# A change to a kernel

A Trainium2 kernel in Tile for eight cores. Each change is traced through the code before it is run; then its result is given, and at the end why.

## The inputs

From the reference program:

~~~python
D_MODEL = 1024
BATCH = 1
SEQ = 1024
DEPTH = 1
N_BRANCHES = 4
MIX_W = D_MODEL // 4
N_GROUPS = 4
GROUP_W = MIX_W // N_GROUPS
POOL_WINDOWS = (2, 4, 8, 16)
SHORT_CONV_K = 3
CONFORMER_CONV_K = 31
CHUNK = 128
COL_POOL = 0
COL_SCONV = MIX_W
COL_CONF = 4 * MIX_W
COL_GMLP = 6 * MIX_W
COL_GATE = 8 * MIX_W
IN_COLS = COL_GATE + N_BRANCHES * D_MODEL
MEM_LEN = 256
N_XA_HEADS = 4
XA_HEAD_DIM = D_MODEL // N_XA_HEADS
N_EXPERTS = 16
N_EXPERT_GROUPS = 4
EXPERTS_PER_GROUP = N_EXPERTS // N_EXPERT_GROUPS
GROUP_SCORE_TOPK = 2
TOP_K = 2
D_EXPERT = D_MODEL // 4
ALPHA = (2 * DEPTH) ** 0.25
BETA = (8 * DEPTH) ** -0.25
LN_EPS = 1e-5
kernel_name = 'hybrid_gated_pool_conv_gmlp_xattn_grouped_moe'
~~~

## The kernel

This version passes the check below. Parts that the changes do not touch are left out, as marked.

~~~python
import numpy as np
from contextlib import ExitStack
import concourse.bass as bass
from concourse import mybir
from concourse.libnrt import PhysicalAddress, get_dma_mask_from_physical, logical_to_physical_core_id
from concourse.kernels.custom_comms.operand import DstId, remote_transfer
from concourse.replica_groups import get_hbm_peer
F32 = mybir.dt.float32
BF16 = mybir.dt.bfloat16
ACT = mybir.ActivationFunctionType
ALU = mybir.AluOpType
AX = mybir.AxisListType
POOL = mybir.EngineType.Pool
NCORES = 8
TOK = 128
D = 1024
HALO = 32
TH = TOK + HALO
TP = TH + TOK
NE = 16
CAP = 48
EPS = 1e-5
ALPHA = 2.0 ** 0.25
A2 = 2.0 * ALPHA
GROUPS = [list(range(8))]
def input_shard_spec():
    return {}
def _tables():
# ... lines 29 to 41 left out
    iota = np.tile(np.arange(CAP, dtype=np.float32) - 128.0, (128, 1))
    low = np.tile(np.tril(np.ones((4, 4), np.float32), -1).reshape(1, 16), (128, 1))
    ident = np.eye(128, dtype=np.float32)
# ... lines 45 to 48 left out
def _phys(lg, slot):
    return logical_to_physical_core_id(lg, slot, trn_type="TRN2")
def kernel(tc, ins, outs):
    nc = tc.nc
    out = outs[0]
    V = nc.vector
# ... lines 55 to 59 left out
    def wview(ap):
        return ap.rearrange("(k p) n -> p k n", p=128)
    def after(dma, dep):
        tc.add_manual_dep(dma.ins, dep.ins.name,
                          mybir.DependencyInfo(mybir.DependencyClass.Sync, mybir.DependencyReason.DATA),
                          reason="load order")
    def pair_send(cc, sem, dst, src):
        for arm in tc.SwitchCoreId([POOL], n=128):
            peer = get_hbm_peer(arm.pa)
            cc.remote_dma_fused([remote_transfer(dst_ids=[DstId(rid=peer.peer_routing_id, pnc=peer.peer_pid)],
                                                 dma_engine_mask=peer.peer_dma_mask, remote_sem=sem.sem, src=src, dst=dst)])
        cc.wait_inc(sem, 16, acquire=[dst])
# ... lines 72 to 83 left out
    ):
        def pst(shape, dt=F32):
            return ps.tile(shape, dt, tag="ps", name="ps")
        def pe_warm(n):
            p_ = pst([128, 512])
            for _ in range(n):
                nc.tensor.matmul(p_[:], lhsT=ident, rhs=cst[:, 0:512], start=True, stop=True)
        def pbk(n=512):
            return psb.tile([128, n], F32, tag="pb", name="pb")
        early = ExitStack()
        ep = early.enter_context(tc.sbuf_pool(name="early", bufs=1))
        es = early.enter_context(tc.sbuf_pool(name="esm", bufs=2))
        xo = ap.tile([128, D], BF16, name="xo")
        xh = ep.tile([HALO, D], BF16, name="xh")
        xp = ep.tile([128, D], BF16, name="xp")
        per = cp.tile([128, 35], F32, name="per")
        cst = cp.tile([128, 528 + CAP], BF16, name="cst")
        vr1 = cp.tile([68, 128], BF16, name="vr1")
        bgr = cp.tile([16, 128], BF16, name="bgr")
        vr2 = cp.tile([10, 128], BF16, name="vr2")
        vr3 = cp.tile([32, 128], BF16, name="vr3")
        ident, idhi, idlo, tri, iota = (cst[:, 0:128], cst[:, 128:256], cst[:, 256:384], cst[:, 384:512],
                                        cst[:, 512:512 + CAP])
        low = cst[:, 512 + CAP:528 + CAP]
        ws_in = cp.tile([128, 4, 128], BF16, name="ws_in")
        pw_in = cp.tile([128, 2, 64], BF16, name="pw_in")
        gmrow = cp.tile([1, 512], BF16, name="gmrow")
        memt = ep.tile([128, 2, D], BF16, name="memt")
        wk = ep.tile([128, 8, 128], BF16, name="wk")
        wv = ep.tile([128, 8, 128], BF16, name="wv")
        kvw = wview(ins["xa_wkv"][0])
        wout = wp.tile([128, 8, D], BF16, name="wout", tag="wout")
        wq = wp.tile([128, 8, D], BF16, name="wq", tag="wq")
        kv = ap.tile([128, 8, 512], BF16, name="kv")
        brP = ap.tile([128, 4, 2, 128], BF16, name="brP")
        mgR = ap.tile([128, 4, 128], BF16, name="mgR")
        l1b = cp.tile([128, 2, D], BF16, name="l1b")
        wbr = ep.tile([128, 4, 2, 512], BF16, name="wbr")
        def v128(ap_):
            return ap_.rearrange("(r c) -> r c", c=128)
        def load_in(c0, parts=1):
            t = ep.tile([128, 8, 512], BF16, name="w%d" % c0, tag="w%d" % c0)
            n = 8 // parts
            for q in range(parts):
                nc.sync.dma_start(out=t[:, q * n:q * n + n, :], in_=w_in[:, q * n:q * n + n, c0:c0 + 512])
            return t
        def load_gate(b, dep=None):
            t = ep.tile([128, 8, 512], BF16, name="wg%d" % b, tag=("wg0", "wg1", "w1024", "w1536")[b])
            d = nc.sync.dma_start(out=t[:], in_=w_in[:, :, bass.ds(half * 512 + (2048 + b * 1024), 512)])
            if dep is not None:
                after(d, dep)
            return t
        vpos = {"cf": 0, "sc": 62, "bg": 68, "cf_ln_g": 0, "cf_ln_b": 2, "pool_scale": 4, "gm_bs": 6,
                "ln1_g": 10, "ln1_b": 18, "ln2_g": 26, "ln2_b": 34}
        def vcol(nm, i):
            return vc2[:, vpos[nm] + i:vpos[nm] + i + 1]
        def scw(i):
            return vc1[:, 62 + i:63 + i]
        def rstd_of(mv, eps):
            ve = sp.tile([128, 1], F32, tag="ve", name="ve")
            V.tensor_scalar(ve[:], mv[:, 1:2], eps, None, ALU.add)
            rs = sp.tile([128, 1], F32, tag="rs", name="rs")
            nc.gpsimd.tensor_tensor(rs[:], ve[:], mhalf[:], ALU.pow)
            return rs
# ... lines 148 to 174 left out
        ones1 = cp.tile([1, 128], BF16, name="ones1")
        V.memset(ones1[:], 1.0)
        mhalf = cp.tile([128, 1], F32, name="mhalf")
        V.memset(mhalf[:], -0.5)
        bd = cp.tile([128, 2, 128], BF16, name="bd")
        V.memset(bd[:], 0.0)
        warm = cp.tile([1, 1], F32, name="warm")
        nc.scalar.activation(warm[:], mhalf[0:1, :], ACT.Gelu_apprx_tanh)
        vps = pst([128, 68], BF16)
        nc.tensor.transpose(vps[:], vr1[0:68, :], ident[:68, :68])
        cfb = cp.tile([128, 62], BF16, name="cfb")
        nc.scalar.copy(cfb[:], vps[:, 0:62])
        vc1 = cp.tile([128, 68], F32, name="vc1")
        V.tensor_copy(vc1[:], vps[:])
        xT = ap.tile([128, 8, TP], BF16, name="xT")
        V.tensor_scalar(xh[:], xh[:], per[:HALO, 34:35], None, ALU.mult)
        for k in range(0, 8, 4):
            p1 = pst([128, 4, TH], BF16)
            for j in range(4):
                nc.tensor.transpose(p1[:, j, HALO:TH], xo[:, bass.ts(k + j, 128)], ident)
            for j in range(4):
                nc.tensor.transpose(p1[:, j, 0:HALO], xh[:, bass.ts(k + j, 128)], ident[:HALO, :HALO])
            if k:
                nc.scalar.copy(xT[:, k:k + 4, 0:TH], p1[:])
            else:
                V.tensor_copy(xT[:, k:k + 4, 0:TH], p1[:])
        diag = ep.tile([128, 62, 128], BF16, name="diag")
        nc.gpsimd.tensor_tensor(diag[:, 36:62, :], ident.rearrange("p (o c) -> p o c", o=1).to_broadcast([128, 26, 128]),
                                cfb[:, 36:62].rearrange("p (k o) -> p k o", o=1).to_broadcast([128, 26, 128]), ALU.mult)
        for k in range(24):
            V.tensor_scalar(diag[:, k, :], ident, vc1[:, k:k + 1], None, ALU.mult)
        cc = cca.enter_context(tc.collective(replica_groups=GROUPS, shared_outs=[kv[:], brP[:], mgR[:]], sems=3))
        s_kv, s_br, s_mg = cc.sems
        last_mm = [None]
        def proj2(wt, c, n=TH):
            p_ = pst([128, 2, n])
            for h in range(2):
                for k in range(8):
                    last_mm[0] = nc.tensor.matmul(p_[:, h, :], lhsT=wt[:, k, c + h * 128:c + h * 128 + 128],
                                                  rhs=xT[:, k, TH - n:TH], start=k == 0, stop=k == 7)
            return p_
        pb = proj2(w_cf, 256)
        pa = proj2(w_cf, 0)
        th = ep.tile([128, 2, TH], F32, name="th")
        nc.scalar.activation(th[:], pb[:], ACT.Tanh, scale=0.5)
        z = ep.tile([128, 2, TH], BF16, name="z")
        V.scalar_tensor_tensor(z[:], th[:], 1.0, pa[:], ALU.add, ALU.mult)
        for k in range(24, 36):
            V.tensor_scalar(diag[:, k, :], ident, vc1[:, k:k + 1], None, ALU.mult)
        puv = pst([128, 512])
        for k in range(8):
            nc.tensor.matmul(puv[:], lhsT=xT[:, k, HALO:TH], rhs=w_gm[:, k, :], start=k == 0, stop=k == 7)
        uv = ep.tile([128, 512], F32, name="uv")
        nc.scalar.activation(uv[:], puv[:], ACT.Gelu_apprx_tanh)
        st2 = sp.tile([128, 6], F32, tag="st", name="st")
        mv2 = sp.tile([128, 2], F32, tag="mv", name="mv")
        V.bn_stats(st2[:], uv[:, 256:512])
        V.bn_aggr(mv2[:], st2[:])
        rs2 = rstd_of(mv2, EPS)
        pcv = pst([128, 256])
        for h in range(2):
            for k in range(31):
                nc.tensor.matmul(pcv[:, h * 128:(h + 1) * 128], lhsT=z[:, h, 2 + k:2 + k + 128],
                                 rhs=diag[:, k * 2 + h, :], start=k == 0, stop=k == 30)
        pgb = pst([128, 512])
        nc.tensor.matmul(pgb[:], lhsT=ones1[:], rhs=gmrow[:], start=True, stop=True)
        gmb = ep.tile([128, 512], F32, name="gmb")
        nc.scalar.copy(gmb[:], pgb[:])
        wsm = ep.tile([128, 4, 128], BF16, name="wsm")
        wsT = ep.tile([128, 4, 128], BF16, name="wsT")
        nc.gpsimd.affine_select(wsm[:], ws_in[:], pattern=[[0, 4], [-1, 128]], compare_op=ALU.is_ge, fill=0.0,
                                base=0, channel_multiplier=1)
        pw = pst([128, 4, 128], BF16)
# ... lines 248 to 252 left out
        vc2 = cp.tile([128, 42], F32, name="vc2")
        V.tensor_copy(vc2[:, 0:10], vps2[:])
        halfv = cp.tile([128, 4], F32, name="halfv")
# ... lines 256 to 258 left out
        hbg = cp.tile([128, 16], F32, name="hbg")
        V.tensor_scalar(hbg[:], vps3[:], 0.5, None, ALU.mult)
        vn = ep.tile([128, 256], F32, name="vn")
        vb = ep.tile([128, 256], BF16, name="vb")
# ... lines 263 to 267 left out
        after(nc.sync.dma_start(out=wk[:], in_=kvw[:, :, bass.ds(pid * 128, 128)]), got_s2)
        after(nc.sync.dma_start(out=wv[:], in_=kvw[:, :, bass.ds(pid * 128 + 1024, 128)]), got_s2)
        wgt.append(load_gate(1, got_s2))
        for nm in ("ln1_g", "ln1_b", "ln2_g", "ln2_b"):
            o = vpos[nm] - 10
            after(nc.sync.dma_start(out=vr3[o:o + 8, :], in_=v128(ins[nm][0])), got_s2)
        cg = ep.tile([128, 2, TH], F32, name="cg")
        nc.scalar.copy(cg[:], pcg[:])
        pp_ = pst([128, 8, 128], BF16)
        for k in range(8):
            nc.tensor.transpose(pp_[:, k, :], xp[:, bass.ts(k, 128)], ident)
        nc.scalar.copy(xT[:, :, TH:TP], pp_[:])
        brT = ep.tile([128, 4, 2, 128], BF16, name="brT")
        st = sp.tile([128, 6], F32, tag="st", name="st")
        mv = sp.tile([128, 2], F32, tag="mv", name="mv")
        V.bn_stats(st[:], pcv[:])
        V.bn_aggr(mv[:], st[:])
        rs = rstd_of(mv, 4.0 * EPS)
        cn = ep.tile([128, 256], BF16, name="cn")
        V.tensor_scalar(cn[:], pcv[:], mv[:, 0:1], rs[:], ALU.subtract, ALU.mult)
        pbg = proj2(w_s2, 0, 128)
        bg = ep.tile([128, 2, 128], F32, name="bg")
        nc.scalar.copy(bg[:], pbg[:])
        psv = pst([128, 256])
        for g in range(4):
            nc.tensor.matmul(psv[:, g * 64:(g + 1) * 64], lhsT=wsT[:, g, :], rhs=vb[:, g * 64:(g + 1) * 64],
                             start=True, stop=True)
        dt_ = ep.tile([128, 256], BF16, name="dt_")
        for g in range(4):
            s_ = slice(g * 64, (g + 1) * 64)
            V.scalar_tensor_tensor(dt_[:, s_], psv[:, s_], vcol("gm_bs", g), uv[:, s_], ALU.add, ALU.mult)
        pct = pst([128, 2, 128], BF16)
        for h in range(2):
            nc.tensor.transpose(pct[:, h, :], cn[:, h * 128:(h + 1) * 128], ident)
        for h in range(2):
            yh = es.tile([128, 128], F32, tag="yh", name="yh")
            tn = es.tile([128, 128], F32, tag="tn", name="tn")
            nc.scalar.activation(tn[:], pct[:, h, :], ACT.Tanh, scale=halfv[:, h:h + 1], bias=halfv[:, 2 + h:3 + h])
            V.tensor_scalar(yh[:], pct[:, h, :], halfv[:, h:h + 1], halfv[:, 2 + h:3 + h], ALU.mult, ALU.add)
            V.scalar_tensor_tensor(brT[:, 2, h, :], tn[:], 1.0, yh[:], ALU.add, ALU.mult)
        pxs = proj2(w_s1, 256)
        pz = proj2(w_s1, 0)
        wgt.append(load_gate(2, last_mm[0]))
        pdt = pst([128, 2, 128], BF16)
        for h in range(2):
            nc.tensor.transpose(pdt[:, h, :], dt_[:, h * 128:(h + 1) * 128], ident)
        cx = ep.tile([128, 2, TH], F32, name="cx")
        V.tensor_tensor(cx[:], cg[:], pxs[:], ALU.mult)
        zp = ep.tile([128, 2, TH], F32, name="zp")
# ... lines 317 to 321 left out
        acc = ep.tile([128, 2, 128], F32, name="acc")
# ... lines 323 to 327 left out
        s2 = ep.tile([128, 2, TH], F32, name="s2")
        s4 = ep.tile([128, 2, TH], F32, name="s4")
        s8 = ep.tile([128, TH], F32, name="s8")
        S = ep.tile([128, 2, 128], F32, name="S")
        pl = ep.tile([128, 2, 128], BF16, name="pl")
# ... lines 333 to 341 left out
        pa_ = pst([128, 2, 128])
# ... lines 343 to 345 left out
        def gate(b, mid=None):
            wg = wgt[b]
            gt = ep.tile([128, 4, 256], F32, name="gt%d" % b)
            gts.append(gt)
            for jj in range(0, 4, 2):
                pg = pst([128, 2, 256])
                for j in range(2):
                    c = (jj + j) * 128
                    for k in range(8):
                        mm = nc.tensor.matmul(pg[:, j, :], lhsT=wg[:, k, c:c + 128], rhs=xT[:, k, HALO:TP],
                                              start=k == 0, stop=k == 7)
                for j in range(2):
                    i = b * 4 + jj + j
                    nc.scalar.activation(gt[:, jj + j, :], pg[:, j, :], ACT.Tanh, scale=0.5, bias=hbg[:, i:i + 1])
                if mid is not None and jj == 0:
                    mid()
            return mm
        macc = [ep.tile([128, 4, 128], F32, name="macc%d" % s) for s in range(2)]
        mgO = ap.tile([128, 4, 128], BF16, name="mgO")
        mgP = ap.tile([128, 4, 128], BF16, name="mgP")
        def term(b, s, j0=0, nj=4):
# ... lines 367 to 374 left out
            if b == 0:
                V.scalar_tensor_tensor(macc[s][:, js], gsl, 1.0, pt[:], ALU.add, ALU.mult)
            else:
                tm = es.tile([128, 4, 128], F32, tag="tm", name="tm")
                V.scalar_tensor_tensor(tm[:, 0:nj], gsl, 1.0, pt[:], ALU.add, ALU.mult)
                if b < 3:
                    nc.gpsimd.tensor_tensor(macc[s][:, js], macc[s][:, js], tm[:, 0:nj], ALU.add)
                else:
                    V.tensor_tensor(mg[:, js], macc[s][:, js], tm[:, 0:nj], ALU.add)
        g0 = gate(0)
        for h in range(2):
            nc.tensor.matmul(pa_[:, h, :], lhsT=bd[:, h, :], rhs=pl[:, h, :], start=True, stop=True)
            nc.scalar.activation(brT[:, 0, h, :], pa_[:, h, :], ACT.Identity, scale=vcol("pool_scale", h))
        pair_send(cc, s_br, brP[:], brT[:])
        for b in range(4):
            after(nc.sync.dma_start(out=wbr[:, b], in_=ins["w_branch"][0][b].rearrange("(k p) n -> p k n", p=128)[:, :, bass.ds(half * 512, 512)]), g0)
        wgt.append(load_gate(3, g0))
        memT = ep.tile([128, 8, 256], BF16, name="memT")
        for a in range(2):
# ... lines 394 to 398 left out
        kvs = ep.tile([128, 512], BF16, name="kvs")
# ... lines 400 to 416 left out
        after(nc.sync.dma_start(out=wout[:, 0:4, :], in_=wov[:, bass.ds(half * 4, 4), :]), g1)
        after(nc.sync.dma_start(out=wout[:, 4:8, :], in_=wov[:, bass.ds(((pid + 1) % 2) * 4, 4), :]), g1)
        term(0, 0)
        g2 = gate(2)
        after(nc.sync.dma_start(out=wq[:, :, 0:512], in_=wqv[:, :, 0:512]), g2)
# ... lines 422 to 424 left out
        def mid3():
            term(2, 1)
            term(2, 0)
            term(3, 1, 0, 2)
            term(3, 0, 0, 2)
        gate(3, mid3)
        warm2 = cp.tile([1, 1], F32, name="warm2")
# ... lines 432 to 446 left out
        after(nc.sync.dma_start(out=wq[:, :, 512:1024], in_=wqv[:, :, 512:1024]), own_mg)
# ... lines 448 to 453 left out
        lp = ctx.enter_context(tc.sbuf_pool(name="late", bufs=1, reuse_waits="tile"))
        wo = lp.tile([128, 8, D], BF16, name="wo", tag="wo")
        wgu = lp.tile([128, 2, 8, 512], BF16, name="wgu")
        wdn = lp.tile([128, 2, 2, D], BF16, name="wdn")
        rw = lp.tile([128, 8, NE], BF16, name="rw")
        rb = lp.tile([1, NE], BF16, name="rb")
        l2b = lp.tile([128, 2, D], BF16, name="l2b")
        l3b = lp.tile([128, 2, D], BF16, name="l3b")
# ... lines 462 to 475 left out
        def ln_stats(pb_, eps):
            st = sp.tile([128, 2, 6], F32, tag="lst", name="lst")
            for n in range(2):
                V.bn_stats(st[:, n, :], pb_[n][:])
            mv = sp.tile([128, 2], F32, tag="mv", name="mv")
            V.bn_aggr(mv[:], st[:].rearrange("p a b -> p (a b)"))
            rs = rstd_of(mv, eps)
            nb = sp.tile([128, 1], F32, tag="nb", name="nb")
            V.scalar_tensor_tensor(nb[:], mv[:, 0:1], -1.0, rs[:], ALU.mult, ALU.mult)
            return mv, rs, nb
        def norm_act(o, pb_, n, ln):
            sl = slice(n * 512, (n + 1) * 512)
            nc.scalar.activation(o[:, sl], pb_[n][:], ACT.Identity, scale=ln[1][:], bias=ln[2][:])
        def norm_dve(o, pb_, n, ln):
            sl = slice(n * 512, (n + 1) * 512)
            V.tensor_scalar(o[:, sl], pb_[n][:], ln[0][:, 0:1], ln[1][:], ALU.subtract, ALU.mult)
        ln1 = ln_stats(pb1, 4.0 * EPS)
        x1n = lp.tile([128, D], BF16, name="x1n")
        norm_act(x1n, pb1, 0, ln1)
        norm_dve(x1n, pb1, 1, ln1)
        x1T = lp.tile([128, 8, 128], BF16, name="x1T")
# ... lines 497 to 499 left out
        for k in range(4):
            nc.scalar.activation(x1T[:, k, :], pT[0][:, k, :], ACT.Identity, scale=vcol("ln1_g", k), bias=vcol("ln1_b", k))
            V.tensor_scalar(x1T[:, 4 + k, :], pT[1][:, k, :], vcol("ln1_g", 4 + k), vcol("ln1_b", 4 + k), ALU.mult, ALU.add)
        x1f = lp.tile([128, D], F32, name="x1f")
        x1hi = lp.tile([128, D], BF16, name="x1hi")
        x1lo = lp.tile([128, D], BF16, name="x1lo")
        for n in range(2):
            norm_act(x1f, pb1, n, ln1)
        for n in range(2):
            sl = slice(n * 512, (n + 1) * 512)
            nc.gpsimd.tensor_tensor(x1f[:, sl], x1f[:, sl], l1b[:, 0, sl], ALU.mult)
        qT = lp.tile([128, 8, 128], BF16, name="qT")
        psc = {}
        nmx = sp.tile([128, 4], F32, tag="nmx", name="nmx")
        ssum = sp.tile([128, 4], F32, tag="ssum", name="ssum")
        rsum = sp.tile([128, 4], F32, tag="rsum", name="rsum")
        ex = lp.tile([128, 4, 256], BF16, name="ex")
        PT = lp.tile([128, 8, 128], BF16, name="PT")
        oT = lp.tile([128, 8, 128], BF16, name="oT")
        def q_(h):
            pq = pst([128, 2, 128])
            for j in range(2):
                c = (2 * h + j) * 128
                for k in range(8):
                    nc.tensor.matmul(pq[:, j, :], lhsT=wq[:, k, c:c + 128], rhs=x1T[:, k, :], start=k == 0, stop=k == 7)
            V.tensor_scalar(qT[:, 2 * h:2 * h + 2, :], pq[:], 1.0 / 16.0, None, ALU.mult)
        def s_(h):
            hs = slice(h, h + 1)
            psc[h] = pbk(256)
            for j in range(2):
                nc.tensor.matmul(psc[h][:], lhsT=qT[:, 2 * h + j, :], rhs=kv[:, 2 * h + j, 0:256], start=j == 0, stop=j == 1)
            V.tensor_reduce(nmx[:, hs], psc[h][:], AX.X, ALU.max, negate=True)
            nc.scalar.activation(ex[:, h, :], psc[h][:], ACT.Exp, bias=nmx[:, hs], accum_out=ssum[:, hs])
        def sm_(h):
            hs = slice(h, h + 1)
            V.reciprocal(rsum[:, hs], ssum[:, hs])
            V.tensor_scalar(ex[:, h, :], ex[:, h, :], rsum[:, hs], 1.0 / ALPHA, ALU.mult, ALU.mult)
        def t_(h):
            pp = pst([128, 2, 128], BF16)
            for a in range(2):
                nc.tensor.transpose(pp[:, a, :], ex[:, h, a * 128:(a + 1) * 128], ident)
            nc.scalar.copy(PT[:, 2 * h:2 * h + 2, :], pp[:])
        def o_(h):
            po = pst([128, 2, 128])
            for j in range(2):
                for a in range(2):
                    nc.tensor.matmul(po[:, j, :], lhsT=kv[:, 2 * h + j, 256 + a * 128:384 + a * 128],
                                     rhs=PT[:, 2 * h + a, :], start=a == 0, stop=a == 1)
            V.tensor_copy(oT[:, 2 * h:2 * h + 2, :], po[:])
        pb2 = []
        def hi_(n):
            sl = slice(n * 512, (n + 1) * 512)
            nc.scalar.copy(x1hi[:, sl], x1f[:, sl])
            nc.gpsimd.tensor_tensor(x1lo[:, sl], x1f[:, sl], x1hi[:, sl], ALU.subtract)
        q_(0)
        q_(1)
        s_(0)
        q_(2)
        sm_(0)
        s_(1)
        t_(0)
        q_(3)
        sm_(1)
        s_(2)
        hi_(0)
        t_(1)
        o_(0)
        sm_(2)
        s_(3)
        hi_(1)
        t_(2)
        o_(1)
        sm_(3)
        for n in range(2):
            sl = slice(n * 512, (n + 1) * 512)
            pb2.append(pbk())
            nc.tensor.matmul(pb2[n][:], lhsT=ones1[:], rhs=l1b[0:1, 1, sl], start=True, stop=False)
            nc.tensor.matmul(pb2[n][:], lhsT=ident, rhs=x1hi[:, sl], start=False, stop=False)
            nc.tensor.matmul(pb2[n][:], lhsT=ident, rhs=x1lo[:, sl], start=False, stop=False)
            if n == 0:
                t_(3)
                o_(2)
        o_(3)
        for n in range(2):
            sl = slice(n * 512, (n + 1) * 512)
            for k in range(8):
                nc.tensor.matmul(pb2[n][:], lhsT=oT[:, k, :], rhs=wo[:, k, sl], start=False, stop=k == 7)
        pe_warm(10)
        identf = lp.tile([128, 128], F32, name="identf")
        nc.gpsimd.tensor_copy(identf[:], ident)
        onesf = lp.tile([1, 128], F32, name="onesf")
        nc.gpsimd.memset(onesf[:], 1.0)
        rwf = lp.tile([128, 8, NE], F32, name="rwf")
        nc.gpsimd.tensor_copy(rwf[:], rw[:])
        rwg = lp.tile([128, 8, NE], F32, name="rwg")
        o = vpos["ln2_g"]
        nc.gpsimd.tensor_tensor(rwg[:], rwf[:], vc2[:, o:o + 8].rearrange("p (k o) -> p k o", o=1).to_broadcast([128, 8, NE]), ALU.mult)
        prb = pst([1, NE])
        for k in range(8):
            nc.tensor.matmul(prb[:], lhsT=vcol("ln2_b", k), rhs=rwf[:, k, :], start=k == 0, stop=k == 7)
        crow = lp.tile([1, NE], F32, name="crow")
        V.tensor_tensor(crow[:], prb[:], rb[:], ALU.add)
        rwh = lp.tile([128, 8, NE], BF16, name="rwh")
        rwl = lp.tile([128, 8, NE], BF16, name="rwl")
        nc.gpsimd.tensor_copy(rwh[:], rwg[:])
        nc.gpsimd.tensor_tensor(rwl[:], rwg[:], rwh[:], ALU.subtract)
        ln2 = ln_stats(pb2, EPS / (ALPHA * ALPHA))
        x2f = lp.tile([128, D], F32, name="x2f")
        norm_act(x2f, pb2, 0, ln2)
        norm_dve(x2f, pb2, 1, ln2)
        x2n = lp.tile([128, D], BF16, name="x2n")
        for n in range(2):
            nc.gpsimd.tensor_copy(x2n[:, n * 512:(n + 1) * 512], x2f[:, n * 512:(n + 1) * 512])
        pT = [pst([128, 4, 128]) for _ in range(2)]
        xhi = [lp.tile([128, 4, 128], BF16, name="xhi%d" % b) for b in range(2)]
        xlo = [lp.tile([128, 4, 128], BF16, name="xlo%d" % b) for b in range(2)]
# ... lines 616 to 620 left out
        for b in range(2):
            nc.scalar.copy(xhi[b][:], pT[b][:])
            V.tensor_tensor(xlo[b][:], pT[b][:], xhi[b][:], ALU.subtract)
        for b in range(2):
            for k in range(4):
                for r_ in (rwh, rwl):
                    nc.tensor.matmul(plg[:], lhsT=xhi[b][:, k, :], rhs=r_[:, b * 4 + k, :], start=False, stop=False)
        for b in range(2):
            for k in range(4):
                nc.tensor.matmul(plg[:], lhsT=xlo[b][:, k, :], rhs=rwh[:, b * 4 + k, :], start=False, stop=b == 1 and k == 3)
        pe_warm(10)
        e_ = sp.tile([128, NE], F32, tag="e_", name="e_")
        nc.scalar.activation(e_[:], plg[:], ACT.Exp, scale=-1.0)
        V.tensor_scalar(e_[:], e_[:], 1.0, None, ALU.add)
        sc = lp.tile([128, 4, 4], F32, name="sc")
        V.reciprocal(sc[:].rearrange("p g e -> p (g e)"), e_[:])
        warm3 = cp.tile([1, 1], F32, name="warm3")
        nc.scalar.activation(warm3[:], e_[0:1, 0:1], ACT.Silu)
        def rank(v, g, name):
            d_ = lp.tile([128, g, 4, 4], F32, name="d" + name)
            t_ = lp.tile([128, g, 4, 4], F32, name="t" + name)
            r_ = lp.tile([128, g, 4], F32, name="r" + name)
            V.tensor_tensor(d_[:], v.rearrange("p g (o j) -> p g o j", o=1).to_broadcast([128, g, 4, 4]),
                            v.rearrange("p g (i o) -> p g i o", o=1).to_broadcast([128, g, 4, 4]), ALU.subtract)
            lw = low.rearrange("p (o i j) -> p o i j", o=1, i=4).to_broadcast([128, g, 4, 4])
            V.scalar_tensor_tensor(t_[:], d_[:], 0.0, lw, ALU.is_equal, ALU.mult)
            V.scalar_tensor_tensor(t_[:], d_[:], 0.0, t_[:], ALU.is_gt, ALU.add)
            V.tensor_reduce(r_[:], t_[:], AX.X, ALU.add)
            return r_
        rk = rank(sc[:], 4, "e")
        top = lp.tile([128, 4, 4], F32, name="top")
        V.tensor_scalar(top[:], rk[:], 1.5, None, ALU.is_lt)
        vals = lp.tile([128, 4, 4], F32, name="vals")
        V.scalar_tensor_tensor(vals[:], rk[:], 1.5, sc[:], ALU.is_lt, ALU.mult)
        gs = lp.tile([128, 1, 4], F32, name="gs")
        V.tensor_reduce(gs[:, 0, :], vals[:], AX.X, ALU.add)
        gr = rank(gs[:], 1, "g")
        first = gr[:, 0, :].rearrange("p (g o) -> p g o", o=1).to_broadcast([128, 4, 4])
        sel = lp.tile([128, NE], BF16, name="sel")
        V.scalar_tensor_tensor(sel[:].rearrange("p (g e) -> p g e", g=4), first, 0.5, top[:], ALU.is_lt, ALU.mult)
        ppos = pst([128, NE])
        nc.tensor.matmul(ppos[:], lhsT=tri, rhs=sel[:], start=True, stop=True)
        S1 = [lp.tile([128, 8, CAP], BF16, name="S1%d" % e) for e in range(2)]
        pposv = ppos[:].rearrange("p (c e o) -> p e c o", e=2, o=1)
        for e in range(2):
            V.tensor_tensor(S1[e][:], iota.rearrange("p (o j) -> p o j", o=1).to_broadcast([128, 8, CAP]),
                            pposv[:, e].to_broadcast([128, 8, CAP]), ALU.is_equal)
        xs = [lp.tile([128, 2, 8, 4, CAP], BF16, name="xs%d" % e) for e in range(2)]
        xr = [lp.tile([128, 2, 8, 4, CAP], BF16, name="xr%d" % e) for e in range(2)]
        yr = lp.tile([128, 8192], BF16, name="yr", tag="wo")
        yrv = [yr[:, 0:4096].rearrange("p (r c) -> p r c", r=8), yr[:, 4096:6144].rearrange("p (r c) -> p r c", r=8),
               yr[:, 6144:8192].rearrange("p (r c) -> p r c", r=8)]
        allo = wp.tile([128, 2, 7, 512], BF16, name="allo", tag="wq")
# ... lines 674 to 676 left out
        s_x, s_y, s_o = cc.sems[0:4], cc.sems[4:7], cc.sems[7:9]
        def dispatch(e, kh, pool):
            for k4 in range(4):
                k = kh * 4 + k4
                p_ = pool()
                pv_ = p_[:, 0:8 * CAP].rearrange("p (s c) -> p s c", s=8)
                nc.tensor.matmul(pv_, lhsT=x2n[:, bass.ts(k, 128)], rhs=S1[e][:], start=True, stop=True)
                if k % 2:
                    nc.scalar.activation(xs[e][:, kh, :, k4, :], pv_, ACT.Identity, scale=vcol("ln2_g", k), bias=vcol("ln2_b", k))
                else:
                    V.tensor_scalar(xs[e][:, kh, :, k4, :], pv_, vcol("ln2_g", k), vcol("ln2_b", k), ALU.mult, ALU.add)
            sem = s_x[e * 2 + kh]
            cc.remote_dma_broadcast_einops(xr[e][:, kh].rearrange("p r k c -> p r (k c)"),
                                           xs[e][:, kh].rearrange("p s k c -> p s (k c)"),
                                           remote_sem=sem, rearrange="R p S f -> S p R f")
            cc.wait_inc(sem, 16, acquire=[xr[e][:, kh]])
        for kh in range(2):
            dispatch(0, kh, lambda: pst([128, 512]))
        pe_warm(8)
        x2b = lp.tile([128, D], BF16, name="x2b")
        for n in range(2):
            sl = slice(n * 512, (n + 1) * 512)
            nc.gpsimd.tensor_tensor(x2b[:, sl], x2f[:, sl], l2b[:, 0, sl], ALU.mult)
        cu = lp.tile([128, 4, 4], F32, name="cu")
        cuf = cu[:].rearrange("p g e -> p (g e)")
        V.scalar_tensor_tensor(cu[:], first, 0.5, vals[:], ALU.is_lt, ALU.mult)
        csum = sp.tile([128, 1], F32, tag="cs", name="cs")
        V.tensor_reduce(csum[:], cuf, AX.X, ALU.add)
        V.tensor_scalar(csum[:], csum[:], ALPHA, None, ALU.mult)
        V.reciprocal(csum[:], csum[:])
        comb = lp.tile([128, NE], F32, name="comb")
        V.tensor_scalar(comb[:], cuf, csum[:], None, ALU.mult)
        combv = comb[:].rearrange("p (c e o) -> p e c o", e=2, o=1)
        G0 = lp.tile([128, 2, 8, 2, 64], BF16, name="G0")
        G = lp.tile([128, 2, 8, 128], BF16, name="G")
        nc.gpsimd.memset(G0[:], 0.0)
        hT = lp.tile([128, 2, 2, 8, 64], BF16, name="hT")
        nc.gpsimd.memset(hT[:], 0.0)
        ysd = wp.tile([128, 8192], BF16, name="ysd", tag="wout")
        ysv = [ysd[:, 0:4096].rearrange("p (r c) -> p r c", r=8), ysd[:, 4096:6144].rearrange("p (r c) -> p r c", r=8),
               ysd[:, 6144:8192].rearrange("p (r c) -> p r c", r=8)]
        def y_send(i):
            cc.remote_dma_broadcast_einops(yrv[i], ysv[i], remote_sem=s_y[i], rearrange="R p S f -> S p R f")
            cc.wait_inc(s_y[i], 16, acquire=[yrv[i]])
        def combine(e, dst, src, last):
            for c in range(8):
                for h in range(2):
                    hs = slice(h * 64, h * 64 + 64)
                    nc.tensor.matmul(dst(h), lhsT=G[hs, e, c, :], rhs=src[hs, c, :], start=False, stop=last and c == 7)
        for e in range(2):
            pgu = [pst([128, 8, CAP]) for _ in range(4)]
            for kh in range(2):
                for i in range(4):
                    c = (i % 2) * 256 + (i // 2) * 128
                    for k in range(4):
                        nc.tensor.matmul(pgu[i][:], lhsT=wgu[:, e, kh * 4 + k, c:c + 128], rhs=xr[e][:, kh, :, k, :],
                                         start=kh == 0 and k == 0, stop=kh == 1 and k == 3)
                    if kh and i % 2:
                        f = i // 2
                        sg = sp.tile([128, 8, CAP], F32, tag="sg", name="sg")
                        nc.scalar.activation(sg[:], pgu[i - 1][:], ACT.Silu)
                        V.tensor_tensor(hT[:, e, f, :, 0:CAP], sg[:], pgu[i][:], ALU.mult)
                if e == 0 and kh == 0:
                    for q in range(2):
                        dispatch(1, q, pbk)
            if e == 0:
                for e2 in range(2):
                    for h in range(2):
                        V.tensor_tensor(G0[:, e2, :, h, 0:CAP], S1[e2][:], combv[:, e2].to_broadcast([128, 8, CAP]), ALU.mult)
                    for c in range(0, 8, 4):
                        pgt = psb.tile([128, 4, 128], BF16, tag="pb", name="pgt")
                        for j in range(4):
                            nc.tensor.transpose(pgt[:, j, :], G0[:, e2, c + j].rearrange("p h j -> p (h j)"), ident)
                        V.tensor_copy(G[:, e2, c:c + 4, :], pgt[:])
                pf = [pbk(), pbk()]
                for n in range(2):
                    sl = slice(n * 512, (n + 1) * 512)
                    nc.tensor.matmul(pf[n][:], lhsT=ones1[:], rhs=l2b[0:1, 1, sl], start=True, stop=False)
                    nc.tensor.matmul(pf[n][:], lhsT=ident, rhs=x2b[:, sl], start=False, stop=False)
                for r_ in range(8):
                    p_ = pst([128, 512])
                    for f in range(2):
# ... lines 759 to 761 left out
                    if r_ % 2:
                        V.tensor_copy(ysv[0][:, r_, :], p_[:])
                    else:
                        nc.scalar.copy(ysv[0][:, r_, :], p_[:])
                y_send(0)
            else:
                for q in range(2):
                    for r_ in range(0, 8, 2):
                        p_ = pst([128, 2, 256])
                        for r2 in range(2):
# ... lines 772 to 776 left out
                        if r_ % 4:
                            V.tensor_copy(ysv[1 + q][:, r_:r_ + 2, :], p_[:])
                        else:
                            nc.scalar.copy(ysv[1 + q][:, r_:r_ + 2, :], p_[:])
                    y_send(1 + q)
        combine(0, lambda h: pf[h][:], yrv[0], False)
        for q in range(2):
            if q:
                pe_warm(3)
            combine(1, lambda h: pf[h][:, q * 256:(q + 1) * 256], yrv[1 + q], q == 1)
        st = sp.tile([128, 2, 6], F32, tag="lst", name="lst")
        for n in range(2):
            V.bn_stats(st[:, n, :], pf[n][:])
        mv = sp.tile([128, 2], F32, tag="mv", name="mv")
        V.bn_aggr(mv[:], st[:].rearrange("p a b -> p (a b)"))
        rs = rstd_of(mv, EPS / (ALPHA * ALPHA))
        x3g = lp.tile([128, D], F32, name="x3g")
        of = lp.tile([128, D], BF16, name="of")
# ... lines 795 to 823 left out
~~~

## The check

Each version is built for the chip and then run in the instruction-level simulator with its race detector on. The run must end, and the outputs must be finite and agree with the reference within bounds. A version can fail by a data race, a semaphore race, a deadlock, NaN or inf, wrong values, a read of memory that it has not written, or a refusal by the build. The simulator fills memory that was never written with NaN and refuses most reads of bytes that still belong to an earlier tile. Tile gives a tile its slot at its first write; tiles of one tag take their slots in the order in which the code first writes them, while other ready work may be reordered; a deadlock over slots is found when the kernel is built.

## Change 1, to the kernel above

~~~diff
--- before.py
+++ after.py
@@ -182,8 +182,6 @@
         nc.scalar.activation(warm[:], mhalf[0:1, :], ACT.Gelu_apprx_tanh)
         vps = pst([128, 68], BF16)
         nc.tensor.transpose(vps[:], vr1[0:68, :], ident[:68, :68])
-        cfb = cp.tile([128, 62], BF16, name="cfb")
-        nc.scalar.copy(cfb[:], vps[:, 0:62])
         vc1 = cp.tile([128, 68], F32, name="vc1")
         V.tensor_copy(vc1[:], vps[:])
         xT = ap.tile([128, 8, TP], BF16, name="xT")
@@ -198,11 +196,11 @@
                 nc.scalar.copy(xT[:, k:k + 4, 0:TH], p1[:])
             else:
                 V.tensor_copy(xT[:, k:k + 4, 0:TH], p1[:])
-        diag = ep.tile([128, 62, 128], BF16, name="diag")
-        nc.gpsimd.tensor_tensor(diag[:, 36:62, :], ident.rearrange("p (o c) -> p o c", o=1).to_broadcast([128, 26, 128]),
-                                cfb[:, 36:62].rearrange("p (k o) -> p k o", o=1).to_broadcast([128, 26, 128]), ALU.mult)
-        for k in range(24):
-            V.tensor_scalar(diag[:, k, :], ident, vc1[:, k:k + 1], None, ALU.mult)
+        identf = cp.tile([128, 128], F32, name="identf")
+        nc.gpsimd.tensor_copy(identf[:], ident)
+        diag = ep.tile([128, 31, 128], BF16, name="diag")
+        for k in range(31):
+            V.tensor_scalar(diag[:, k, :], ident, vc1[:, 2 * k:2 * k + 1], None, ALU.mult)
         cc = cca.enter_context(tc.collective(replica_groups=GROUPS, shared_outs=[kv[:], brP[:], mgR[:]], sems=3))
         s_kv, s_br, s_mg = cc.sems
         last_mm = [None]
@@ -219,8 +217,10 @@
         nc.scalar.activation(th[:], pb[:], ACT.Tanh, scale=0.5)
         z = ep.tile([128, 2, TH], BF16, name="z")
         V.scalar_tensor_tensor(z[:], th[:], 1.0, pa[:], ALU.add, ALU.mult)
-        for k in range(24, 36):
-            V.tensor_scalar(diag[:, k, :], ident, vc1[:, k:k + 1], None, ALU.mult)
+        cacc = ep.tile([128, 128], F32, name="cacc")
+        nc.gpsimd.tensor_scalar(cacc[:], z[:, 1, 2:130], vc1[:, 1:2], None, ALU.mult)
+        for k in range(1, 31):
+            nc.gpsimd.scalar_tensor_tensor(cacc[:], z[:, 1, 2 + k:130 + k], vc1[:, 2 * k + 1:2 * k + 2], cacc[:], ALU.mult, ALU.add)
         puv = pst([128, 512])
         for k in range(8):
             nc.tensor.matmul(puv[:], lhsT=xT[:, k, HALO:TH], rhs=w_gm[:, k, :], start=k == 0, stop=k == 7)
@@ -231,11 +231,9 @@
         V.bn_stats(st2[:], uv[:, 256:512])
         V.bn_aggr(mv2[:], st2[:])
         rs2 = rstd_of(mv2, EPS)
-        pcv = pst([128, 256])
-        for h in range(2):
-            for k in range(31):
-                nc.tensor.matmul(pcv[:, h * 128:(h + 1) * 128], lhsT=z[:, h, 2 + k:2 + k + 128],
-                                 rhs=diag[:, k * 2 + h, :], start=k == 0, stop=k == 30)
+        pcv = pbk(256)
+        for k in range(31):
+            nc.tensor.matmul(pcv[:, 0:128], lhsT=z[:, 0, 2 + k:2 + k + 128], rhs=diag[:, k, :], start=k == 0, stop=k == 30)
         pgb = pst([128, 512])
         nc.tensor.matmul(pgb[:], lhsT=ones1[:], rhs=gmrow[:], start=True, stop=True)
         gmb = ep.tile([128, 512], F32, name="gmb")
@@ -278,13 +276,6 @@
             nc.tensor.transpose(pp_[:, k, :], xp[:, bass.ts(k, 128)], ident)
         nc.scalar.copy(xT[:, :, TH:TP], pp_[:])
         brT = ep.tile([128, 4, 2, 128], BF16, name="brT")
-        st = sp.tile([128, 6], F32, tag="st", name="st")
-        mv = sp.tile([128, 2], F32, tag="mv", name="mv")
-        V.bn_stats(st[:], pcv[:])
-        V.bn_aggr(mv[:], st[:])
-        rs = rstd_of(mv, 4.0 * EPS)
-        cn = ep.tile([128, 256], BF16, name="cn")
-        V.tensor_scalar(cn[:], pcv[:], mv[:, 0:1], rs[:], ALU.subtract, ALU.mult)
         pbg = proj2(w_s2, 0, 128)
         bg = ep.tile([128, 2, 128], F32, name="bg")
         nc.scalar.copy(bg[:], pbg[:])
@@ -296,15 +287,6 @@
         for g in range(4):
             s_ = slice(g * 64, (g + 1) * 64)
             V.scalar_tensor_tensor(dt_[:, s_], psv[:, s_], vcol("gm_bs", g), uv[:, s_], ALU.add, ALU.mult)
-        pct = pst([128, 2, 128], BF16)
-        for h in range(2):
-            nc.tensor.transpose(pct[:, h, :], cn[:, h * 128:(h + 1) * 128], ident)
-        for h in range(2):
-            yh = es.tile([128, 128], F32, tag="yh", name="yh")
-            tn = es.tile([128, 128], F32, tag="tn", name="tn")
-            nc.scalar.activation(tn[:], pct[:, h, :], ACT.Tanh, scale=halfv[:, h:h + 1], bias=halfv[:, 2 + h:3 + h])
-            V.tensor_scalar(yh[:], pct[:, h, :], halfv[:, h:h + 1], halfv[:, 2 + h:3 + h], ALU.mult, ALU.add)
-            V.scalar_tensor_tensor(brT[:, 2, h, :], tn[:], 1.0, yh[:], ALU.add, ALU.mult)
         pxs = proj2(w_s1, 256)
         pz = proj2(w_s1, 0)
         wgt.append(load_gate(2, last_mm[0]))
@@ -381,10 +363,28 @@
                     nc.gpsimd.tensor_tensor(macc[s][:, js], macc[s][:, js], tm[:, 0:nj], ALU.add)
                 else:
                     V.tensor_tensor(mg[:, js], macc[s][:, js], tm[:, 0:nj], ALU.add)
-        g0 = gate(0)
+        nc.tensor.transpose(pcv[:, 128:256], cacc[:], identf[:])
+        def pool_mm():
+            for h in range(2):
+                nc.tensor.matmul(pa_[:, h, :], lhsT=bd[:, h, :], rhs=pl[:, h, :], start=True, stop=True)
+                nc.scalar.activation(brT[:, 0, h, :], pa_[:, h, :], ACT.Identity, scale=vcol("pool_scale", h))
+        st = sp.tile([128, 6], F32, tag="st", name="st")
+        mv = sp.tile([128, 2], F32, tag="mv", name="mv")
+        V.bn_stats(st[:], pcv[:])
+        V.bn_aggr(mv[:], st[:])
+        rs = rstd_of(mv, 4.0 * EPS)
+        cn = ep.tile([128, 256], BF16, name="cn")
+        V.tensor_scalar(cn[:], pcv[:], mv[:, 0:1], rs[:], ALU.subtract, ALU.mult)
+        g0 = gate(0, pool_mm)
+        pct = pst([128, 2, 128], BF16)
         for h in range(2):
-            nc.tensor.matmul(pa_[:, h, :], lhsT=bd[:, h, :], rhs=pl[:, h, :], start=True, stop=True)
-            nc.scalar.activation(brT[:, 0, h, :], pa_[:, h, :], ACT.Identity, scale=vcol("pool_scale", h))
+            nc.tensor.transpose(pct[:, h, :], cn[:, h * 128:(h + 1) * 128], ident)
+        for h in range(2):
+            yh = es.tile([128, 128], F32, tag="yh", name="yh")
+            tn = es.tile([128, 128], F32, tag="tn", name="tn")
+            nc.scalar.activation(tn[:], pct[:, h, :], ACT.Tanh, scale=halfv[:, h:h + 1], bias=halfv[:, 2 + h:3 + h])
+            V.tensor_scalar(yh[:], pct[:, h, :], halfv[:, h:h + 1], halfv[:, 2 + h:3 + h], ALU.mult, ALU.add)
+            V.scalar_tensor_tensor(brT[:, 2, h, :], tn[:], 1.0, yh[:], ALU.add, ALU.mult)
         pair_send(cc, s_br, brP[:], brT[:])
         for b in range(4):
             after(nc.sync.dma_start(out=wbr[:, b], in_=ins["w_branch"][0][b].rearrange("(k p) n -> p k n", p=128)[:, :, bass.ds(half * 512, 512)]), g0)
@@ -508,6 +508,17 @@
         for n in range(2):
             sl = slice(n * 512, (n + 1) * 512)
             nc.gpsimd.tensor_tensor(x1f[:, sl], x1f[:, sl], l1b[:, 0, sl], ALU.mult)
+        onesf = lp.tile([1, 128], F32, name="onesf")
+        nc.gpsimd.memset(onesf[:], 1.0)
+        rwf = lp.tile([128, 8, NE], F32, name="rwf")
+        nc.gpsimd.tensor_copy(rwf[:], rw[:])
+        rwg = lp.tile([128, 8, NE], F32, name="rwg")
+        o = vpos["ln2_g"]
+        nc.gpsimd.tensor_tensor(rwg[:], rwf[:], vc2[:, o:o + 8].rearrange("p (k o) -> p k o", o=1).to_broadcast([128, 8, NE]), ALU.mult)
+        rwh = lp.tile([128, 8, NE], BF16, name="rwh")
+        rwl = lp.tile([128, 8, NE], BF16, name="rwl")
+        nc.gpsimd.tensor_copy(rwh[:], rwg[:])
+        nc.gpsimd.tensor_tensor(rwl[:], rwg[:], rwh[:], ALU.subtract)
         qT = lp.tile([128, 8, 128], BF16, name="qT")
         psc = {}
         nmx = sp.tile([128, 4], F32, tag="nmx", name="nmx")
@@ -551,58 +562,46 @@
             sl = slice(n * 512, (n + 1) * 512)
             nc.scalar.copy(x1hi[:, sl], x1f[:, sl])
             nc.gpsimd.tensor_tensor(x1lo[:, sl], x1f[:, sl], x1hi[:, sl], ALU.subtract)
+        def resid(n):
+            sl = slice(n * 512, (n + 1) * 512)
+            pb2.append(pbk())
+            nc.tensor.matmul(pb2[n][:], lhsT=ones1[:], rhs=l1b[0:1, 1, sl], start=True, stop=False)
+            nc.tensor.matmul(pb2[n][:], lhsT=ident, rhs=x1hi[:, sl], start=False, stop=False)
+            nc.tensor.matmul(pb2[n][:], lhsT=ident, rhs=x1lo[:, sl], start=False, stop=False)
         q_(0)
         q_(1)
         s_(0)
         q_(2)
+        s_(1)
         sm_(0)
-        s_(1)
+        q_(3)
+        hi_(0)
+        s_(2)
+        sm_(1)
         t_(0)
-        q_(3)
-        sm_(1)
-        s_(2)
-        hi_(0)
+        hi_(1)
+        s_(3)
+        sm_(2)
         t_(1)
         o_(0)
-        sm_(2)
-        s_(3)
-        hi_(1)
         t_(2)
         o_(1)
         sm_(3)
-        for n in range(2):
-            sl = slice(n * 512, (n + 1) * 512)
-            pb2.append(pbk())
-            nc.tensor.matmul(pb2[n][:], lhsT=ones1[:], rhs=l1b[0:1, 1, sl], start=True, stop=False)
-            nc.tensor.matmul(pb2[n][:], lhsT=ident, rhs=x1hi[:, sl], start=False, stop=False)
-            nc.tensor.matmul(pb2[n][:], lhsT=ident, rhs=x1lo[:, sl], start=False, stop=False)
-            if n == 0:
-                t_(3)
-                o_(2)
+        resid(0)
+        t_(3)
+        o_(2)
+        resid(1)
         o_(3)
         for n in range(2):
             sl = slice(n * 512, (n + 1) * 512)
             for k in range(8):
                 nc.tensor.matmul(pb2[n][:], lhsT=oT[:, k, :], rhs=wo[:, k, sl], start=False, stop=k == 7)
-        pe_warm(10)
-        identf = lp.tile([128, 128], F32, name="identf")
-        nc.gpsimd.tensor_copy(identf[:], ident)
-        onesf = lp.tile([1, 128], F32, name="onesf")
-        nc.gpsimd.memset(onesf[:], 1.0)
-        rwf = lp.tile([128, 8, NE], F32, name="rwf")
-        nc.gpsimd.tensor_copy(rwf[:], rw[:])
-        rwg = lp.tile([128, 8, NE], F32, name="rwg")
-        o = vpos["ln2_g"]
-        nc.gpsimd.tensor_tensor(rwg[:], rwf[:], vc2[:, o:o + 8].rearrange("p (k o) -> p k o", o=1).to_broadcast([128, 8, NE]), ALU.mult)
         prb = pst([1, NE])
         for k in range(8):
             nc.tensor.matmul(prb[:], lhsT=vcol("ln2_b", k), rhs=rwf[:, k, :], start=k == 0, stop=k == 7)
         crow = lp.tile([1, NE], F32, name="crow")
         V.tensor_tensor(crow[:], prb[:], rb[:], ALU.add)
-        rwh = lp.tile([128, 8, NE], BF16, name="rwh")
-        rwl = lp.tile([128, 8, NE], BF16, name="rwl")
-        nc.gpsimd.tensor_copy(rwh[:], rwg[:])
-        nc.gpsimd.tensor_tensor(rwl[:], rwg[:], rwh[:], ALU.subtract)
+        pe_warm(12)
         ln2 = ln_stats(pb2, EPS / (ALPHA * ALPHA))
         x2f = lp.tile([128, D], F32, name="x2f")
         norm_act(x2f, pb2, 0, ln2)
@@ -628,7 +627,7 @@
         for b in range(2):
             for k in range(4):
                 nc.tensor.matmul(plg[:], lhsT=xlo[b][:, k, :], rhs=rwh[:, b * 4 + k, :], start=False, stop=b == 1 and k == 3)
-        pe_warm(10)
+        pe_warm(11)
         e_ = sp.tile([128, NE], F32, tag="e_", name="e_")
         nc.scalar.activation(e_[:], plg[:], ACT.Exp, scale=-1.0)
         V.tensor_scalar(e_[:], e_[:], 1.0, None, ALU.add)
@@ -662,7 +661,7 @@
         nc.tensor.matmul(ppos[:], lhsT=tri, rhs=sel[:], start=True, stop=True)
         S1 = [lp.tile([128, 8, CAP], BF16, name="S1%d" % e) for e in range(2)]
         pposv = ppos[:].rearrange("p (c e o) -> p e c o", e=2, o=1)
-        for e in range(2):
+        def slots(e):
             V.tensor_tensor(S1[e][:], iota.rearrange("p (o j) -> p o j", o=1).to_broadcast([128, 8, CAP]),
                             pposv[:, e].to_broadcast([128, 8, CAP]), ALU.is_equal)
         xs = [lp.tile([128, 2, 8, 4, CAP], BF16, name="xs%d" % e) for e in range(2)]
@@ -690,26 +689,40 @@
                                            xs[e][:, kh].rearrange("p s k c -> p s (k c)"),
                                            remote_sem=sem, rearrange="R p S f -> S p R f")
             cc.wait_inc(sem, 16, acquire=[xr[e][:, kh]])
-        for kh in range(2):
-            dispatch(0, kh, lambda: pst([128, 512]))
-        pe_warm(8)
         x2b = lp.tile([128, D], BF16, name="x2b")
         for n in range(2):
             sl = slice(n * 512, (n + 1) * 512)
             nc.gpsimd.tensor_tensor(x2b[:, sl], x2f[:, sl], l2b[:, 0, sl], ALU.mult)
+        slots(0)
+        dispatch(0, 0, lambda: pst([128, 512]))
+        slots(1)
+        dispatch(0, 1, lambda: pst([128, 512]))
         cu = lp.tile([128, 4, 4], F32, name="cu")
         cuf = cu[:].rearrange("p g e -> p (g e)")
-        V.scalar_tensor_tensor(cu[:], first, 0.5, vals[:], ALU.is_lt, ALU.mult)
         csum = sp.tile([128, 1], F32, tag="cs", name="cs")
+        comb = lp.tile([128, NE], F32, name="comb")
+        nc.gpsimd.scalar_tensor_tensor(cu[:], first, 0.5, vals[:], ALU.is_lt, ALU.mult)
         V.tensor_reduce(csum[:], cuf, AX.X, ALU.add)
-        V.tensor_scalar(csum[:], csum[:], ALPHA, None, ALU.mult)
-        V.reciprocal(csum[:], csum[:])
-        comb = lp.tile([128, NE], F32, name="comb")
-        V.tensor_scalar(comb[:], cuf, csum[:], None, ALU.mult)
+        nc.gpsimd.tensor_scalar(comb[:], cuf, csum[:], 1.0 / ALPHA, ALU.divide, ALU.mult)
         combv = comb[:].rearrange("p (c e o) -> p e c o", e=2, o=1)
         G0 = lp.tile([128, 2, 8, 2, 64], BF16, name="G0")
         G = lp.tile([128, 2, 8, 128], BF16, name="G")
         nc.gpsimd.memset(G0[:], 0.0)
+        for e in range(2):
+            nc.gpsimd.tensor_tensor(G0[:, e, :, :, 0:CAP], S1[e][:].rearrange("p c (o j) -> p c o j", o=1).to_broadcast([128, 8, 2, CAP]),
+                                    combv[:, e].rearrange("p c (o q) -> p c o q", o=1).to_broadcast([128, 8, 2, CAP]), ALU.mult)
+        pf = [pbk(), pbk()]
+        for n in range(2):
+            sl = slice(n * 512, (n + 1) * 512)
+            nc.tensor.matmul(pf[n][:], lhsT=ones1[:], rhs=l2b[0:1, 1, sl], start=True, stop=False)
+            nc.tensor.matmul(pf[n][:], lhsT=ident, rhs=x2b[:, sl], start=False, stop=False)
+        pe_warm(3)
+        def g_transpose(e):
+            for c in range(0, 8, 4):
+                pgt = psb.tile([128, 4, 128], BF16, tag="pb", name="pgt")
+                for j in range(4):
+                    nc.tensor.transpose(pgt[:, j, :], G0[:, e, c + j].rearrange("p h j -> p (h j)"), ident)
+                nc.scalar.copy(G[:, e, c:c + 4, :], pgt[:])
         hT = lp.tile([128, 2, 2, 8, 64], BF16, name="hT")
         nc.gpsimd.memset(hT[:], 0.0)
         ysd = wp.tile([128, 8192], BF16, name="ysd", tag="wout")
@@ -739,20 +752,9 @@
                 if e == 0 and kh == 0:
                     for q in range(2):
                         dispatch(1, q, pbk)
+                    g_transpose(0)
+                    g_transpose(1)
             if e == 0:
-                for e2 in range(2):
-                    for h in range(2):
-                        V.tensor_tensor(G0[:, e2, :, h, 0:CAP], S1[e2][:], combv[:, e2].to_broadcast([128, 8, CAP]), ALU.mult)
-                    for c in range(0, 8, 4):
-                        pgt = psb.tile([128, 4, 128], BF16, tag="pb", name="pgt")
-                        for j in range(4):
-                            nc.tensor.transpose(pgt[:, j, :], G0[:, e2, c + j].rearrange("p h j -> p (h j)"), ident)
-                        V.tensor_copy(G[:, e2, c:c + 4, :], pgt[:])
-                pf = [pbk(), pbk()]
-                for n in range(2):
-                    sl = slice(n * 512, (n + 1) * 512)
-                    nc.tensor.matmul(pf[n][:], lhsT=ones1[:], rhs=l2b[0:1, 1, sl], start=True, stop=False)
-                    nc.tensor.matmul(pf[n][:], lhsT=ident, rhs=x2b[:, sl], start=False, stop=False)
                 for r_ in range(8):
                     p_ = pst([128, 512])
                     for f in range(2):
@@ -765,6 +767,7 @@
                         nc.scalar.copy(ysv[0][:, r_, :], p_[:])
                 y_send(0)
             else:
+                combine(0, lambda h: pf[h][:], yrv[0], False)
                 for q in range(2):
                     for r_ in range(0, 8, 2):
                         p_ = pst([128, 2, 256])
@@ -779,7 +782,6 @@
                         else:
                             nc.scalar.copy(ysv[1 + q][:, r_:r_ + 2, :], p_[:])
                     y_send(1 + q)
-        combine(0, lambda h: pf[h][:], yrv[0], False)
         for q in range(2):
             if q:
                 pe_warm(3)
~~~

### Trace

1. Hunks, in diff order.
 - `cfb` and its copy go.
 - `identf` (F32, 512 B per partition) moves to `cp`. `diag` shrinks from 62 to 31 planes, all on Vector.
 - `cacc` [128,128] F32 is new: 31 GpSimd operations on `z[:, 1]`.
 - `pcv` moves from tag `ps` to `pb`; only columns 0:128 come from matmuls.
 - The LayerNorm and tanh block of branch 2 moves to either side of `gate(0, pool_mm)`; an fp32 transpose fills `pcv[:, 128:256]`.
 - `onesf`, `rwf`, `rwg`, `rwh`, `rwl` are made earlier.
 - The attention helpers are reordered; `resid(n)` is factored out; the warm counts change.
 - `slots(e)` is split around `dispatch(0, …)`; `x2b` moves up; `cu`, `comb`, `G0` go to GpSimd.
 - `pf` opens before the expert loop; `g_transpose` uses `pb`; `combine(0)` moves into e=1.

2. Convolution indices. The old code used `diag[:, k * 2 + h, :]`, built from column 2k+h of `vc1` or, for planes 36:62, of `cfb`. The new `diag[:, k, :]` takes column 2k: 0, 30, 60 for k=0, 15, 30. The new chain takes column 2k+1: 1, 31, 61. All lie in the 62 columns of `cf`. Its windows are `z[:, 1, 2:130]` at k=0, 17:145 at k=15 and 32:160 at k=30, with TH=160. Each tap is used once per half and no window overruns.

3. Orientation and writers. `z.T @ diag` gives token rows by channel columns. `cacc` has channels on partitions, and `nc.tensor.transpose(pcv[:, 128:256], cacc[:], identf[:])` turns it to tokens by channels. Input, identity and output are all F32. The first GpSimd operation writes all of `cacc`; the other thirty read and write it in place. `identf` is filled earlier by `nc.gpsimd.tensor_copy(identf[:], ident)`.

4. Could the transpose spoil `pcv[:, 0:128]` in the same bank? That accumulation ended at k=30, earlier in the TensorE stream. The Trainium skill's PSUM page says a clearing write resets has_written bits over the bank and leaves data that it does not write. No later matmul adds to columns 0:128, so the sums remain. `V.bn_stats(st[:], pcv[:])` is traced after both writers, so all 256 columns are defined. Factor 2 in `z` is retained, as is `4.0 * EPS`.

5. GpSimd legality. The chain reads `z`, `vc1` and `cacc`, all SBUF. `cu` reads `gr` and `vals`; `comb` reads `cu` and `csum`; `G0` reads `S1` and `comb`: also SBUF. No PSUM operand reaches GpSimd. Whether the builder takes `scalar_tensor_tensor` and `ALU.divide` on this engine, the Trainium skill does not say; nothing printed refuses them. This remains a risk.

6. In-place dependency. Operation k+1 reads what operation k wrote, on the same partitions, so each Q7 core meets only its own 16 partitions. Tile also tracks the dependency on `cacc`.

7. `gate(0, pool_mm)`. `mid` is called at jj=0. `pa_` is first written there: first writes run `pg`, `pa_`, `pg`, `pct`. The activation reading `pa_` frees it without waiting on a later tile. `pl` and `bd` are made earlier. `brT[:, 0]` and `brT[:, 2]` are both written before `pair_send(cc, s_br, brP[:], brT[:])`, so the transfer waits for them. `cn` is made before `pct` is transposed, and `halfv` comes from an earlier line.

8. Holding `pcv`. It occupies one `pb` slot from the convolution to `cn`. Does anything between need `pb` and also feed `cn`? The printed operations between use `pst`; some lines are left out. `cacc`, `identf` and the statistics need no further `pb` tile. No printed line forms a cycle.

9. Moved router preparation. `rwf` reads `rw`, whose declaration precedes the left-out loads; the load line is not printed. `rwg` reads `vc2[:, o:o+8]` at columns 26:34. The `ln1_g` part of `vc2` is already read in `x1T`; all four vectors share `vr3`. The exact fill line is left out. `prb` and the logits still find `rwf`, `rwh`, `rwl` under the same names.

10. Attention order: `q_(0) q_(1) s_(0) q_(2) s_(1) sm_(0) q_(3) hi_(0) s_(2) sm_(1) t_(0) hi_(1) s_(3) sm_(2) t_(1) o_(0) t_(2) o_(1) sm_(3)`. Every `s_(h)` follows `q_(h)`, every `t_(h)` follows `sm_(h)`, and every `o_(h)` follows `t_(h)`; the last are `sm_(3)`, `t_(3)`, `o_(3)`. `resid(0)` follows `s_(3)`, so score tiles need no `pb2` release. `hi_(0)` and `hi_(1)` precede their residual reads. Append order gives `pb2[0]`, then `pb2[1]`, and both stay open until `wo`.

11. Slots and dispatch. `slots(0)` writes `S1[0]` before `dispatch(0, 0, …)`; `slots(1)` writes `S1[1]` before `G0` and dispatch 1. `ppos` holds one `ps` slot through the first dispatch. The four dispatch tiles drain through copies that do not need `slots(1)`, so another slot suffices. `pgu` needs four `ps` slots in the existing code; with `ppos` held, three remain.

12. Combine weights. Old: multiply by the reciprocal of `csum*ALPHA`. New: `cuf / csum * (1/ALPHA)`, the same quantity. `csum` sums two selected scores 1/(1+e), which are positive, so no zero divide arises. `combv[:, e]` is [128,8,1]; splitting q=1 gives [128,8,1,1], broadcast to [128,8,2,48]. `S1` broadcasts likewise. The destination is `G0[:, e, :, :, 0:CAP]`, same shape, three free dimensions as in `rank`. Columns 48:64 keep the memset zeros.

13. Early `pf`. Two `pb` slots are now held while each of eight `dispatch(1, …)` tiles and four `pgt` tiles passes through `pb`. With only two slots, the first dispatch tile would wait on `pf`, whose final reader needs that dispatch: a deadlock. The pool declaration is left out. Eight banks less at least four for `pgu` allow at most four `pb`. With three or four, a dispatch tile is evicted into `xs` and a `pgt` into `G`, with no need of `pf`, so it rotates. Printed lines do not settle the count. Sending dispatch 1 through `pbk` while `pgu` fills `ps` fits a four/four division.

14. Accumulation into `pf`. `start=True` comes once per bank, then the identity matmul, then combines with `start=False`. `g_transpose` uses other live tiles, hence other banks, so these bits stay set. The final matmul remains in `combine(1, …)`.

15. `combine(0)` in e=1 makes TensorE wait for `yrv[0]`. Each core issues `y_send(0)` at the end of e=0, before that wait; its inputs need no combine result. Thus peers cannot wait in a ring. `G` for e=0 was copied at e=0, kh=0. Outputs `ysv[1]` and `ysv[2]` come after; their semaphores `s_y[1]`, `s_y[2]` are separate.

16. Space. `early` loses 31×256 = 7936 B of `diag` and gains 512 B. `cp` gains 512 B and loses `cfb`, 124 B before padding; `late` loses 512 B. No phase grows beyond a few hundred bytes. The transpose of `x2f` in left-out lines can still find `identf`.

17. Weighing. No certain fault emerged. The riskiest new access is the `dispatch(1, q, pbk)` allocation while `pf = [pbk(), pbk()]` is live; each extra tile closes by its own copy into `xs` or `G`, given a third slot. GpSimd operation support is second. The forecast is a pass, with deadlock the leading alternative.

Verdict before the run: it passes the check (chance of passing: 69 in 100).

### Result

The version was refused by the build.

~~~text
ValueError: I-283: Engine Pool is invalid for TensorScalarPtr instruction. Must be DVE. A scalar_tensor_tensor runs only on the Vector engine (DVE), and the compiler refuses the program. Use nc.vector.scalar_tensor_tensor
~~~

## Trying a fix

The build refuses a TensorScalarPtr instruction on engine Pool and names `scalar_tensor_tensor`, which runs only on DVE. Step 5 left that support open. The change issues the operation from GpSimd at two places: thirty times in the `cacc` chain, for k from 1 to 30, and once for `cu`. The chain comes first in the code, so its line `nc.gpsimd.scalar_tensor_tensor(cacc[:], …)` set the refusal off; the line for `cu` carries the same slip. A repair can issue both from Vector with the same operands. Splitting each tap into a GpSimd multiply and add would need another tile and thirty more instructions. The GpSimd `tensor_scalar` that starts `cacc` comes before the chain and is not named, so it stays.

~~~diff
--- before.py
+++ after.py
@@ -221,5 +221,5 @@
         nc.gpsimd.tensor_scalar(cacc[:], z[:, 1, 2:130], vc1[:, 1:2], None, ALU.mult)
         for k in range(1, 31):
-            nc.gpsimd.scalar_tensor_tensor(cacc[:], z[:, 1, 2 + k:130 + k], vc1[:, 2 * k + 1:2 * k + 2], cacc[:], ALU.mult, ALU.add)
+            V.scalar_tensor_tensor(cacc[:], z[:, 1, 2 + k:130 + k], vc1[:, 2 * k + 1:2 * k + 2], cacc[:], ALU.mult, ALU.add)
         puv = pst([128, 512])
         for k in range(8):
@@ -702,5 +702,5 @@
         csum = sp.tile([128, 1], F32, tag="cs", name="cs")
         comb = lp.tile([128, NE], F32, name="comb")
-        nc.gpsimd.scalar_tensor_tensor(cu[:], first, 0.5, vals[:], ALU.is_lt, ALU.mult)
+        V.scalar_tensor_tensor(cu[:], first, 0.5, vals[:], ALU.is_lt, ALU.mult)
         V.tensor_reduce(csum[:], cuf, AX.X, ALU.add)
         nc.gpsimd.tensor_scalar(comb[:], cuf, csum[:], 1.0 / ALPHA, ALU.divide, ALU.mult)
~~~

No `scalar_tensor_tensor` remains on GpSimd, and Vector already runs this operation elsewhere. All operands start at partition 0, and the dependencies through `cacc` and `cu` are tracked, so no tile or byte is added. What the refusal may have hidden is `ALU.divide` with a pointer scalar on GpSimd for `comb`, or a slot deadlock over `pf` in tag `pb`. Both are possible, but a pass is more likely. Chance of passing: 68 in 100.

The patched version was refused by the build.

~~~text
AssertionError: tensor_scalar on nc.gpsimd: op0=divide and op1=mult must each be one of bypass, add, subtract, mult, max, min, is_equal, is_gt, is_ge, is_le, is_lt, the Pool engine's TENSOR_SCALAR op set (neuron-cc: NCC_IXCG966 "Instruction engine check failed (Pool)"; a bit-vector op pair is a Vector-engine-only form there, NCC_IBIR766). not_equal and the bit-vector ops run on nc.vector.tensor_scalar; divide, pow, mod and abs_max on neither engine's tensor_scalar
~~~

### A second try, on top of the first

The run shows the first fault gone; another that it hid now shows. The build refuses a GpSimd `tensor_scalar` with op0=divide and op1=mult, and adds that divide runs on neither engine's `tensor_scalar`. The line is the one for `comb`, with `csum[:]`, `1.0 / ALPHA`, `ALU.divide, ALU.mult`; step 5 had left it open. The change put it in place of scaling `csum` by `ALPHA`, taking its reciprocal and multiplying. Moving it to Vector would not help. A repair has to form 1/(`csum`·`ALPHA`) without divide: Vector's `tensor_scalar` and `reciprocal` do so on the 128 sums, as before the change. The multiply into `comb` can stay on GpSimd, in the single-multiply form that starts `cacc`. No other printed line uses `ALU.divide`.

~~~diff
--- before.py
+++ after.py
@@ -704,5 +704,7 @@
         V.scalar_tensor_tensor(cu[:], first, 0.5, vals[:], ALU.is_lt, ALU.mult)
         V.tensor_reduce(csum[:], cuf, AX.X, ALU.add)
-        nc.gpsimd.tensor_scalar(comb[:], cuf, csum[:], 1.0 / ALPHA, ALU.divide, ALU.mult)
+        V.tensor_scalar(csum[:], csum[:], ALPHA, None, ALU.mult)
+        V.reciprocal(csum[:], csum[:])
+        nc.gpsimd.tensor_scalar(comb[:], cuf, csum[:], None, ALU.mult)
         combv = comb[:].rearrange("p (c e o) -> p e c o", e=2, o=1)
         G0 = lp.tile([128, 2, 8, 2, 64], BF16, name="G0")
~~~

Divide is gone, and mult is in the list that the message allows for GpSimd. The two Vector operations work in place on `csum`, as the passing kernel did, and `comb` gets the same value up to rounding. No tile is added. A slot deadlock over `pf` in tag `pb`, or a fault in the four-dimensional GpSimd write of `G0`, may still be hidden; neither is certain, so a pass is favoured. Chance of passing: 70 in 100.

The patched version passed the check.

The run confirms that the build takes the Vector `scalar_tensor_tensor` lines and the GpSimd multiply for `comb`, and that the values stay within bounds; the patched version was not run on a chip. It cures both refusals for the check. It gives up part of the change: the thirty accumulating steps of the `cacc` chain and `cu` leave GpSimd, so that share of the convolution no longer runs beside Vector's own work.

## Why change 1 failed

Two rules of the build decide the case, both taken from its messages: a `scalar_tensor_tensor` belongs to Vector, and divide is not an operation of `tensor_scalar` on GpSimd or on Vector. Before the change `cu` was issued through `V` and `csum` went through `V.reciprocal`, so neither rule was broken; the convolution's taps went to TensorE. Shapes, values and slots play no part in either refusal.

On a chip. The build refuses this version, so no program exists and nothing reaches a chip.

The trace in hindsight. Step 5 left the deciding question open. It asked whether the builder takes `scalar_tensor_tensor` and `ALU.divide` on GpSimd, answered "nothing printed refuses them", and left both as a risk. The only engine rule it tested was the one on PSUM operands. Both open questions turned out badly.

The printed code gave a warning. Every printed `scalar_tensor_tensor` in the kernel before the change is issued through `V`, `cu` included, while its printed `nc.gpsimd` compute calls are `tensor_tensor`, `tensor_copy`, `memset` and `affine_select`. No printed line there uses `ALU.divide`; the weights go through `V.reciprocal`. The usage alone proves neither rule, but it made engine support the leading candidate. Steps 6 and 12 then checked the chain's order and the algebra of the division without those questions being closed.

Step 17 forecast a pass, which was wrong, and ranked deadlock as the leading alternative and engine support second, the wrong way round. The patched version keeps the early `pf = [pbk(), pbk()]` with `dispatch(1, q, pbk)` and passes, so the suspected slot deadlock is not present there.

To carry over. When a change moves an operation to another engine or gives it another ALU operation, check that exact instruction and its ALU operations against that engine before its data flow: `scalar_tensor_tensor` is Vector only, and `tensor_scalar` takes no divide on either engine, though its multiply by a pointer scalar builds on GpSimd here.
